# A change to a kernel

A Trainium2 kernel in raw Bass. Each change is traced through the code before it is run; then its result is given, and at the end why.

## The inputs

From the reference program:

~~~python
D_MODEL = 1024
BATCH = 1
SEQ = 512
DEPTH = 2
MIX_WIDTH = D_MODEL
ATTN_HEAD_DIM = 128
ATTN_HEADS = (MIX_WIDTH // 2) // ATTN_HEAD_DIM
ATTN_WIDTH = ATTN_HEADS * ATTN_HEAD_DIM
IDX_HEADS = 8
IDX_HEAD_DIM = 64
TOPK_MAX = 256
LRU_WIDTH = MIX_WIDTH - ATTN_WIDTH
LRU_BLOCKS = 8
LRU_BLOCK = LRU_WIDTH // LRU_BLOCKS
CONV_WIDTH = 4
LRU_C = 8.0
D_FF = 4 * D_MODEL
ROPE_THETA = 10000.0
Q_BLOCK = 128
LN_EPS = 1e-5
N_MOD = 6
SPLIT_SIZES = (ATTN_WIDTH, ATTN_WIDTH, ATTN_WIDTH,
               IDX_HEADS * IDX_HEAD_DIM, IDX_HEAD_DIM, IDX_HEADS,
               LRU_WIDTH, LRU_WIDTH)
IN_COLS = sum(SPLIT_SIZES)
kernel_name = "hymba_dsa_rglru_deepnorm_adaln"
~~~

The reference program's inputs, by name, type and shape:

~~~text
x: float32 [1, 512, 1024]
c: float32 [1, 1024]
positions: int32 [1, 512]
w_mod: float32 [2, 1024, 6144]
b_mod: float32 [2, 6144]
w_in: float32 [2, 1024, 3144]
conv_w: float32 [2, 4, 512]
conv_b: float32 [2, 512]
w_gate_a: float32 [2, 8, 64, 64]
b_gate_a: float32 [2, 512]
w_gate_x: float32 [2, 8, 64, 64]
b_gate_x: float32 [2, 512]
lru_lambda: float32 [2, 512]
g_attn_out: float32 [2, 512]
g_lru_out: float32 [2, 512]
w_out: float32 [2, 1024, 1024]
ln1_g: float32 [2, 1024]
ln1_b: float32 [2, 1024]
w_up: float32 [2, 1024, 4096]
w_down: float32 [2, 4096, 1024]
ln2_g: float32 [2, 1024]
ln2_b: float32 [2, 1024]
~~~

## The kernel

This version passes the check below. Parts that the changes do not touch are left out, as marked.

~~~python
import numpy as np
import concourse.bass as bass
from concourse import mybir
from contextlib import ExitStack
F32 = mybir.dt.float32
F32R = mybir.dt.float32r
I32 = mybir.dt.int32
ALU = mybir.AluOpType
ACT = mybir.ActivationFunctionType
AX_X = mybir.AxisListType.X
P = 128
DEPTH, D, T, DFF = 2, 1024, 512, 4096
DK = D // P
TT = T // P
HEADS, DH = 4, 128
IDX_HEADS, IDX_DH = 8, 64
# ... lines 17 to 19 left out
LT = LW // P
# ... lines 21 to 31 left out
for _name, _n in (("q", AW), ("k", AW), ("v", AW), ("qi", IDX_HEADS * IDX_DH), ("kiwi", IDX_DH + IDX_HEADS),
# ... lines 33 to 35 left out
KIWI = IDX_DH + IDX_HEADS
PRE = ["qi", "xr", "v", "k", "q", "yg", "out0", "out1"]
CHUNK = ["up0", "up1", "down0", "down1"]
NC = DFF // D
PAIRS = 4
GROUPS = len(PRE) + NC * len(CHUNK)
# ... lines 42 to 78 left out
_pre[6] = [f"idx{u}" for u in range(1, len(IDX), 2)] + [f"s{u}" for u in range(1, 16, 3)] + ["at1", "at3", "out12"]
# ... lines 80 to 85 left out
def uses_before(b, name, l, c=None):
    per = len(_pre[b]) + NC * len(_chunk[b]) + len(_post[b])
    if c is not None:
        return l * per + c * len(_chunk[b]) + (len(_pre[b]) + _chunk[b].index(name) + 1)
    if name in _post[b]:
        return l * per + (len(_pre[b]) + NC * len(_chunk[b]) + _post[b].index(name) + 1)
    return l * per + (_pre[b].index(name) + 1)
RING = 4
RING_TILES = [f"qi{m}" for m in range(4)] + ["kiwi", "kiwi_swapped"] + [n + str(m) for n in "vkq" for m in range(HEADS)]
def ring_of(name, m=""):
    return RING_TILES.index(f"{name}{m}") % RING
# ... lines 97 to 103 left out
def trunk_kernel(nc, A, out):
    ctx = ExitStack()
    with ctx:
# ... lines 107 to 133 left out
        qi = sb("qi_rot", [P, 4, T], F32, b_at)
# ... lines 135 to 163 left out
        cos_m, sin_m, cos_i, sin_i = (sb(n, [P, T]) for n in ("cos_m", "sin_m", "cos_i", "sin_i"))
# ... lines 165 to 180 left out
        ring = sb("turned_ring", [P, RING, T], F32, rope_at)
# ... lines 182 to 188 left out
        blk = sb("gate_blocks", [P, 2, LT, P])
        vecs = sb("vecs", [P, DEPTH, P])
        vec = sb("vec", [P, NV])
        ident = sb("ident", [P, P])
        ones_d = sb("ones_d", [P, P])
        csil = sb("csil", [P, DK])
        csil_w = sb("csil_window", [P, DK, 2 * MOD_ROWS - 1])
        quad_rows = sb("quad_rows", [P, MOD_ROWS])
        csil_d = sb("csil_d", [P, DK])
        mods = sb("mods", [P, 6 * DK])
        modn = sb("modn", [P, MODS_NEXT])
        gains = sb("gains", [P, 8, DK])
        small = sb("small", [P, 4, 16])
        wi = sb("wi", [P, TT, IDX_HEADS])
        best = sb("best", [P, 8])
        eps = sb("eps", [P, 1])
        stat = sb("stat", [P, 8, TT])
        neg_sp = sb("neg_sp", [P, LT])
        freq = sb("freq", [P, 2])
        spt = sb("spt", [P, 4, DEPTH, LT])
        negm, rsum, rinv = (small[:, n, :] for n in range(3))
        attn_ss, mix_var, mix_root = small[:, 3, 0:TT], small[:, 3, TT:TT + 2 * TT], stat[:, 4:6, :].rearrange("p a t -> p (a t)")
        banks = [ctx.enter_context(nc.psum_tensor(f"bank{b}", [P, T], F32)) for b in range(8)]
        def sem(name):
            return ctx.enter_context(nc.semaphore(name))
        full_s = [sem(f"bank_full{b}") for b in range(8)]
        free_s = [sem(f"bank_free{b}") for b in range(8)]
        raw_in = [sem(f"raw_in{s}") for s in range(PAIRS)]
        kiwi_in, kiwi_hi_s, kiwi_lo_s = sem("kiwi_in"), sem("kiwi_hi_done"), sem("kiwi_lo_done")
        hi_split, lo_split = sem("hi_split"), sem("lo_split")
        pair_used = sem("pair_used")
        lo_turn = sem("lo_turn")
        mod_in = [sem(f"mod_in{s}") for s in range(MR)]
        first_mod_in = [sem(f"first_mod_in{n}") for n in range(NEXT_PAIRS)]
        mods_out = sem("mods_out")
        mod_used = sem("mod_used")
        mod_rows_s, mods_turned = sem("mod_rows_out"), sem("mods_turned")
        mod_sum = sem("mod_sum")
        gate_in = sem("gate_in")
        xn_ready = sem("xn_ready")
        a_hi_s, a_lo_s = sem("a_hi_done"), sem("a_lo_done")
# ... lines 230 to 236 stand in the diff
        attn_max, mask_ready = sem("attn_max"), sem("mask_ready")
        attn_sq, root_diag_s = sem("attn_squared"), sem("root_roots_ready")
        lru_squared = sem("decay_squared")
        pv_done = sem("pv_done")
        sq_ready, sq_added = sem("squares_ready"), sem("squares_added")
        ln_sq_s, ln_q_s, ln_s_s = sem("ln_squared"), sem("ln_q_added"), sem("ln_s_added")
        var_done, root_done = sem("var_done"), sem("root_done")
        roots_ready = sem("roots_ready")
        loads_begun, turns_begun = sem("loads_begun"), sem("turns_begun")
        gains_ready, vec_ready = sem("gains_ready"), sem("vec_ready")
        dve_step = sem("dve_step")
        p_in_c, p_in_b, p_b, p_in_small, p_in_pos, p_const = sem("p_in_c"), sem("p_in_b_mod"), sem("p_b_mod_turned"), sem("p_in_small"), sem("p_in_pos"), sem("p_const")
        x_in = [sem(f"x_in{s}") for s in range(FIRST_STAGES)]
        p_c, x_turned = sem("p_c_turned"), sem("x_turned")
        first_rows_s, first_cols_s, first_gains = sem("first_rows_out"), sem("first_cols_turned"), sem("first_gains")
        p_pe, p_act, p_dve = sem("p_pe"), sem("p_act"), sem("p_dve")
        p_ang, p_sin = sem("p_angles"), sem("p_sines")
        y_turned = [sem(f"y_turned{b}") for b in range(8)]
        gb_in, y_centred, y_rooted, y_scaled, stored = (sem(n) for n in ("gb_in", "y_centred", "y_rooted", "y_scaled", "stored"))
        y_left, y_right = sem("y_left_out"), sem("y_right_out")
        class Chain:
            def __init__(self, eng, s):
                self.eng, self.s, self.n = eng, s, 0
            def __call__(self, ins):
                ins.then_inc(self.s, 1)
                self.n += 1
            def settle(self):
                if self.n:
                    self.eng.wait_ge(self.s, self.n)
            def restart(self):
                self.settle()
                if self.n:
                    self.eng.sem_clear(self.s)
                self.n = 0
        def layers(eng, body):
            for l in range(DEPTH):
                body(l)
        def chunks(eng, l, body):
            with eng.Fori(0, NC - 1) as c:
                body(l, c, False)
            body(l, NC - 1, True)
# ... lines 278 to 293 left out
        def load_first_mod(eng, s, half):
            col = half * D + s * 2 * P
            eng.dma_start(first_mod[2 * s + half][:, :, :], A["w_mod"][0, :, col:col + 2 * P]
                          .rearrange("(k p) n -> p k n", p=P)).then_inc(first_mod_in[2 * s + half], 16)
        @block.sync
        def _(sp):
# ... lines 300 to 307 left out
            for s in range(FIRST_STAGES):
# ... lines 309 to 314 left out
                load_in(0, "qi", s)
            def layer(l):
                for name in PRE[:6]:
                    for p in range(PAIRS):
                        if l or name != "qi":
                            load_in(l, name, p)
                    if name == "qi":
# ... lines 322 to 342 left out
            sp.wait_ge(full_s[7], uses_before(7, "up13", DEPTH - 1, NC - 1) + 1)
            for dst, name in ((g_last, "ln2_g"), (b_last, "ln2_b")):
                sp.dma_start(dst[:, :], A[name][DEPTH - 1:DEPTH, :].broadcast_to([P, D])).then_inc(gb_in, 16)
            def store(n, half):
                sp.dma_start(out[0, n * P:(n + 1) * P, half * T:(half + 1) * T],
                             ys[:, n, half * T:(half + 1) * T]).then_inc(stored, 16)
# ... lines 349 to 355 left out
        def _(pool):
# ... lines 357 to 372 left out
            gp.memset(blk[:, :, :, :], 0.0).then_inc(p_const, 1)
            gp.memset(eps[:, :], LN_EPS).then_inc(p_const, 1)
            pool.wait_ge(p_const, 7)
            def layer(l):
                pool.wait_ge(full_s[7], uses_before(7, "out13", l))
                for g, name in enumerate(("w_gate_a", "w_gate_x")):
                    for par in range(2):
                        pool.dma_start(blk[64 * par:64 * par + 64, g, :, 64 * par:64 * par + 64],
# ... lines 381 to 418 left out
                if l < DEPTH - 1:
                    with pool.Fori(0, NC - 1) as c:
# ... lines 421 to 428 left out
        def _(pe):
# ... lines 430 to 442 left out
            def first_strips(s):
# ... lines 444 to 446 left out
                for half in range(2):
                    pe.wait_ge(first_mod_in[2 * s + half], 16)
                    for kk in range(DK):
                        at = kk % QUADS * QUAD
                        last = mm(banks[7][at:at + MOD_ROWS, half * 2 * P:(half + 1) * 2 * P],
                                  csil_w[:, kk, MOD_ROWS - 1:2 * MOD_ROWS - 1], first_mod[2 * s + half][:, kk, :],
                                  start=(half == 0 and kk < QUADS), stop=(half == 1 and kk >= DK - QUADS))
# ... lines 454 to 468 left out
            def summed_pair(col, tiles, count):
                pe.wait_ge(mod_sum, count)
                for s in range(2):
                    last = mm(banks[7][:, col + s:col + s + 1], tiles[:, 0, s * P:(s + 1) * P], ones_d[:, 0:1],
                              start=True, stop=True)
                last.then_inc(mod_used, 1)
            def late_mod(l, n):
                if n == 0:
                    pe.wait_ge(free_s[7], uses_before(7, "out13", l))
                    pe.wait_ge(mods_out, l * (NC + 1) + 1)
# ... lines 479 to 543 left out
            def idx_scores(i, l, heads=range(IDX_HEADS)):
                pe.wait_ge(rope_done, l * 13 + 5)
# ... lines 546 to 548 left out
                for h in heads:
                    u = IDX.index((i, h))
                    b, rows = 5 + u % 2, slice(h % 2 * IDX_DH, (h % 2 + 1) * IDX_DH)
                    mm(banks[b][:, 0:(i + 1) * P], qi[rows, h // 2, i * P:(i + 1) * P],
# ... lines 553 to 558 left out
            def keep_busy(n, b=6):
                for _ in range(n):
                    mm(banks[b][:, :], ident_r[:, :], ident_r[:, :].unsqueeze(1).broadcast_to([P, TT, P]), start=True, stop=True)
            def turn_y(b, n, ms):
                for m in ms:
                    last = turn(banks[b][:, m % 4 * P:(m % 4 + 1) * P], x[:, m, n * P:(n + 1) * P], ident[:, :])
                return last
            def turn_left():
                for b in range(4):
                    pe.wait_ge(free_s[b], uses_before(b, f"down0{b}", DEPTH - 1, NC - 1) + 1)
                for n in range(TT):
                    turn_y(n, n, range(4)).then_inc(y_turned[n], 1)
            def last_norm(l, n):
                def add(col, src, first=False, stop=False):
                    for t in range(TT):
                        last = mm(banks[4][:, col + t:col + t + 1], src[:, t * P:(t + 1) * P], ones_d[:, 0:1],
                                  start=first and t == 0, stop=stop and t == TT - 1)
                    return last
                pe.wait_ge(ln_s_s, n)
                pe.wait_ge(free_s[4], uses_before(4, "sums_b", l))
                add(0, ln_s, first=True)
                pe.wait_ge(ln_q_s, n * (DK - 2) + 2)
                add(TT, ln_q)
                for b in (5, 6):
                    pe.wait_ge(free_s[b], uses_before(b, f"down1{b - 4}", l, NC - 1) + 1)
                for t in (1, 2):
                    turn_y(4 + t, t, range(4, DK - 1))
                pe.wait_ge(free_s[7], uses_before(7, "down13", l, NC - 1) + 1)
                add(0, x[:, DK - 1, :])
                pe.wait_ge(ln_sq_s, n * DK)
                add(TT, ln_sq[:, (DK - 1) % 2, :], stop=True).then_inc(full_s[4], 1)
                for t in (1, 2):
                    turn_y(4 + t, t, range(DK - 1, DK)).then_inc(y_turned[4 + t], 1)
                turn_y(7, 3, range(4, DK)).then_inc(y_turned[7], 1)
                pe.wait_ge(free_s[4], uses_before(4, "sums_b", l) + 1)
                turn_y(4, 0, range(4, DK)).then_inc(y_turned[4], 1)
            def layer_norm(l, tail, n):
                def add(col, src, first=False, stop=False):
                    for t in range(TT):
# ... lines 598 to 610 stand in the diff
                mm(banks[5][:, :], ones_d[:, :], ln_s[:, :], start=True, stop=True).then_inc(full_s[5], 1)
                pe.wait_ge(roots_ready, l * 3 + (3 if tail else 2))
                spread(4, "rb" + tail, l, stat[:, 3, :])
                keep_busy(LN_FILL)
            def layer(l):
                def turn_mods():
                    pe.wait_ge(mod_rows_s, l + 1)
                    pe.sem_inc(turns_begun, 1)
                    for t in range(TT):
                        last = mm(banks[7][:, t * MOD_ROWS:(t + 1) * MOD_ROWS], mod_rows[:, t * P:(t + 1) * P],
                                  quad_rows[:, :], start=True, stop=True)
                    last.then_inc(mods_turned, 1)
                if l == 0:
                    first_strips(0)
                    first_cols(0)
                    turn_vectors()
                    pe.wait_ge(p_act, 2)
                    group("qi", l, a_high, a_low, a_ready(l * 2 * DK), between={
                        at: (lambda f, s: lambda: f(s))(f, s) for s in range(1, FIRST_STAGES)
                        for at, f in ((8 * s - 8, first_strips), (8 * s - 6, first_cols))})
                    pe.wait_ge(p_const, 7)
                    late_mod(l, 0)
                else:
                    group("qi", l, a_high, a_low, a_ready(l * 2 * DK), between={HALF: lambda: late_mod(l, 0)})
                late_mod(l, 1)
                pe.wait_ge(kiwi_lo_s, l + 1)
                pe.wait_ge(free_s[4], uses_before(4, "kiwi", l))
                for kk in range(DK):
                    o = banks[4][0:KIWI, :]
                    mm(o, kiwi_hi[:, kk, :], a_hi[:, kk, :], start=(kk == 0), stop=False)
                    mm(o, kiwi_hi[:, kk, :], a_lo[:, kk, :], start=False, stop=False)
                    last = mm(o, kiwi_lo[:, kk, :], a_hi[:, kk, :], start=False, stop=(kk == DK - 1))
                last.then_inc(full_s[4], 1)
                def idx_pair(i, j):
                    return lambda: idx_scores(i, l, (2 * j, 2 * j + 1))
                def turn_v(m):
                    def run():
                        pe.wait_ge(free_s[m], uses_before(m, f"v{m}", l) + 1)
                        pe.wait_ge(free_s[4], uses_before(4, f"vt{m}", l))
                        for n in range(TT):
                            last = turn(banks[4][:, n * P:(n + 1) * P], ring[:, ring_of("v", m), n * P:(n + 1) * P], ident[:, :])
                        last.then_inc(full_s[4], 1)
                    return run
                def turn_wi():
                    pe.wait_ge(free_s[4], uses_before(4, "kiwi", l) + 1)
                    pe.wait_ge(free_s[4], uses_before(4, "wi", l))
                    for n in range(TT):
                        last = turn(banks[4][:, n * IDX_HEADS:(n + 1) * IDX_HEADS],
                                    ring[64:64 + IDX_HEADS, ring_of("kiwi"), n * P:(n + 1) * P],
# ... lines 660 to 673 left out
                def gate_pair(m):
                    def run():
                        pe.wait_ge(gate_in, l * 64 + 64)
                        pe.wait_ge(conv_done, l * LT + (m + 1))
                        for g, (b, name) in enumerate(((4, f"gr{m}"), (5, f"gi{m}"))):
                            pe.wait_ge(free_s[b], uses_before(b, name, l))
                            mm(banks[b][:, :], blk[:, g, m, :], xc[:, m, :], start=True, stop=True).then_inc(full_s[b], 1)
# ... lines 681 to 719 left out
                pe.wait_ge(rope_done, l * 13 + 13)
# ... lines 721 to 751 left out
                group("out1", l, mix_hi, mix_lo, nothing, order=OUT_ORDER, mods_before=l * (NC + 1) + 2, spaced=True)
                layer_norm(l, "", l * 2 + 1)
                def chunk(l, c, last):
# ... lines 755 to 762 left out
                    group("down1", l, b_high, b_low, nothing, c, spaced=last, between={HALF: turn_left} if last and l == DEPTH - 1 else None,
                          mods_before=l * (NC + 1) + c + 3 if l < DEPTH - 1 else None)
# ... lines 765 to 771 left out
        def _(act):
# ... lines 773 to 786 left out
            af(vecs[:, 0, 0:6 * DK], banks[1][:, 0:6 * DK], ACT.Copy).then_inc(p_act, 1)
            def vectors_out():
                act.wait_ge(p_pe, 1)
                act.wait_ge(first_gains, 2)
                for l in range(DEPTH):
                    last = af(vecs[:, l, 0:NV], banks[0][:, l * P:l * P + NV], ACT.Copy)
# ... lines 793 to 798 left out
                af(spt[:, 0, :, :], spt[:, 0, :, :], ACT.Exp, scale=-1.0).then_inc(p_sin, 1)
            def split_hi(name, l, p, c=None):
                g = group_at(name, l, c)
                act.wait_ge(raw_in[p], 16 * (g + 1))
                if p < PAIRS - 1:
                    act.wait_ge(pair_used, g * (PAIRS - 1) + (p + 1))
                elif name == "qi":
                    act.wait_ge(full_s[7], uses_before(7, "out13", l))
                elif name == "up0":
                    act.wait_ge(full_s[7], uses_before(7, "up13", l, c))
                else:
                    names = CHUNK if c is not None else PRE
                    prev = names[names.index(name) - 1]
                    b = bank_set(prev) + 3
                    act.wait_ge(full_s[b], uses_before(b, f"{prev}3", l, c) + 1)
                for src, hi, _ in pair_views(name, p):
                    last = af(hi, src, ACT.Copy)
                last.then_inc(hi_split, 1)
            def a_tile(l, blk, kk):
                n = l * 2 * DK + (blk * DK + kk)
                g, b = gains[:, 4 * blk, kk:kk + 1], gains[:, 4 * blk + 1, kk:kk + 1]
                act.wait_ge(xn_ready, n + 1)
                act.wait_ge(a_lo_s, n + 1)
                if kk:
                    af(full[:, kk % 2, :], x[:, kk, :], ACT.Identity, bias=b, scale=g)
                af(a_hi[:, kk, :], x[:, kk, :], ACT.Identity, bias=b, scale=g).then_inc(a_hi_s, 1)
            def first_stage(s):
                act.wait_ge(mod_used, 2 * s + 2)
                if s >= 2:
                    act.wait_ge(first_cols_s, s - 1)
                af(first_rows[:, s % 2, :], banks[7][:, :], ACT.Copy).then_inc(first_rows_s, 1)
                split_hi("qi", 0, s)
                act.wait_ge(first_gains, 2 * s + 2)
                for kk in (2 * s, 2 * s + 1):
                    src, g, b = banks[5 + kk % 2][:, :], gains[:, 0, kk:kk + 1], gains[:, 1, kk:kk + 1]
                    act.wait_ge(x_turned, kk + 1)
                    act.wait_ge(a_lo_s, kk + 1)
                    af(full[:, kk % 2, :], src, ACT.Identity, bias=b, scale=g)
# ... lines 837 to 844 stand in the diff
                for p in range(PAIRS - 1):
                    split_hi(nxt, l, p, c if nc_ is None else nc_)
                takeout()
                split_hi(nxt, l, PAIRS - 1, c if nc_ is None else nc_)
            def ln_squares(l, base, ms, name, c=None):
                for m in ms:
                    b = bank_set(name) + m % 4
                    act.wait_ge(free_s[b], uses_before(b, f"{name}{m % 4}", l, c) + 1)
                    if m:
                        act.wait_ge(ln_q_s, base * (DK - 2) + m)
                    af(ln_sq[:, m % 2, :] if m else ln_q[:, :], x[:, m, :], ACT.Square).then_inc(ln_sq_s, 1)
            def root(n):
                act.wait_ge(var_done, n)
                af(stat[:, 2, :], stat[:, 2, :], ACT.Sqrt).then_inc(root_done, 1)
            def layer(l):
                if l == 0:
                    for s in range(FIRST_STAGES):
                        first_stage(s)
                        if s == 0:
                            vectors_out()
                        if s == 1:
                            lambdas()
                        if s == 2:
                            act.wait_ge(p_ang, 1)
                            for dst, src in ((sin_m, 0), (sin_i, 1), (cos_m, 2), (cos_i, 3)):
                                af(dst[:, :], ang[:, src, :], ACT.Sin).then_inc(p_sin, 1)
                else:
                    act.wait_ge(gains_ready, l * 2 + 1)
                    for kk in range(DK):
                        a_tile(l, 0, kk)
                        if kk == 1:
                            split_hi("qi", l, 2)
                        if kk == 3:
# ... lines 878 to 885 stand in the diff
                        return
                    if t < 4:
                        act.wait_ge(rope_done, l * 13 + (t + 1))
                    elif t < 6:
                        act.wait_ge(rope_done, l * 13 + 5)
                        act.wait_ge(full_s[4], uses_before(4, "wi", l) + 1)
                    elif t < 6 + HEADS:
                        act.wait_ge(full_s[4], uses_before(4, f"vt{t - 6}", l) + 1)
                    else:
                        act.wait_ge(rope_done, l * 13 + (t - 4))
                def rope_tile(name, dst, m, scale=1.0, half=64):
                    r = ring_of(name, m)
                    act.wait_ge(full_s[m], uses_before(m, f"{name}{m}", l) + 1)
                    af(dst, banks[m][:, :], ACT.Copy, scale=scale)
                    ring_free(name, m)
                    for at in range(0, P, 2 * half):
                        af(ring[at:at + half, r, :], banks[m][at + half:at + 2 * half, :], ACT.Copy, scale=scale)
# ... lines 903 to 910 stand in the diff
                ring_free("kiwi_swapped")
                act.wait_ge(full_s[4], uses_before(4, "kiwi", l) + 1)
                af(ring[0:KIWI, ring_of("kiwi"), :], banks[4][0:KIWI, :], ACT.Copy)
                af(ring[0:32, ring_of("kiwi_swapped"), :], banks[4][32:64, :], ACT.Copy)
                af(ring[32:64, ring_of("kiwi_swapped"), :], banks[4][0:32, :], ACT.Copy).then_inc(free_s[4], 1)
                def xr_out():
                    for m in range(LT):
                        act.wait_ge(full_s[m], uses_before(m, f"xr{m}", l) + 1)
                        af(xr[:, m, CONV - 1:], banks[m][:, :], ACT.Copy).then_inc(free_s[m], 1)
                def idx_relu(i, heads=range(IDX_HEADS)):
                    if (i, heads[0]) == IDX[0]:
                        act.wait_ge(a_lo_s, l * 2 * DK + (DK + 2))
                    for h in heads:
                        u = IDX.index((i, h))
                        b = 5 + u % 2
                        act.wait_ge(full_s[b], uses_before(b, f"idx{u}", l) + 1)
                        act.wait_ge(idx_acc, l * len(IDX) + (u + 1))
                        af(rel[:, u % 2, 0:(i + 1) * P], banks[b][:, 0:(i + 1) * P], ACT.Relu).then_inc(free_s[b], 1)
                split_hi("v", l, 0)
# ... lines 930 to 939 stand in the diff
                    for m in range(LT):
                        act.wait_ge(full_s[m], uses_before(m, f"yg{m}", l) + 1)
                        af(yg[:, m, :], banks[m][:, :], ACT.Gelu_apprx_tanh).then_inc(free_s[m], 1)
                def v_out_first():
                    for m in range(HEADS):
                        ring_free("v", m)
                        act.wait_ge(full_s[m], uses_before(m, f"v{m}", l) + 1)
                        af(ring[:, ring_of("v", m), :], banks[m][:, :], ACT.Copy).then_inc(free_s[m], 1)
                def vt_out(m):
                    act.wait_ge(full_s[4], uses_before(4, f"vt{m}", l) + 1)
                    af(v[:, :, m * DH:(m + 1) * DH], banks[4][:, :].rearrange("p (t d) -> p t d", t=TT),
                       ACT.Copy).then_inc(free_s[4], 1)
                for p in range(PAIRS - 1):
                    idx_relu(2 + p // 2, range(p % 2 * 4, p % 2 * 4 + 4))
                    split_hi("k", l, p)
                idx_relu(3, range(4, 8))
                v_out_first()
                split_hi("k", l, PAIRS - 1)
                for p in range(PAIRS):
                    for m in ((0, 1), (2,), (3,), ())[p]:
                        vt_out(m)
                    if p < PAIRS - 1:
                        split_hi("q", l, p)
                def k_out():
                    for m in range(HEADS):
                        rope_tile("k", k[:, m, :], m)
                k_out()
                split_hi("q", l, PAIRS - 1)
                def q_out():
                    for m in range(HEADS):
                        rope_tile("q", q[:, m, :], m, SCALE)
                def gate_out(m):
                    for b, name, dst, bias in ((4, "gr", th, "b_gate_a"), (5, "gi", gi, "b_gate_x")):
                        act.wait_ge(full_s[b], uses_before(b, f"{name}{m}", l) + 1)
                        af(dst[:, m, :], banks[b][:, :], ACT.Sigmoid, bias=vcol(bias, m)).then_inc(free_s[b], 1)
                split_hi("yg", l, 0)
                gate_out(0)
                gate_out(1)
                split_hi("yg", l, 1)
# ... lines 979 to 998 left out
                def probs_turned(u):
# ... lines 1000 to 1009 left out
                    af(probs_t[:, u % 2, 0:n], banks[b][:, 0:n], ACT.Copy).then_inc(free_s[b], 1)
                def attn_squares(i):
                    b = i % 2
                    act.wait_ge(free_s[b], uses_before(b, f"o{i}", l) + 1)
                    af(ring[:, i, :], an[:, i, :], ACT.Square, accum_out=attn_ss[:, i:i + 1]).then_inc(attn_sq, 1)
# ... lines 1015 to 1036 left out
                def lru_high(m):
                    act.wait_ge(m_full, l * LT + (m + 2))
                    af(lru_hi[:, m, :], xc[:, m, :], ACT.Copy).then_inc(b_hi_s, 1)
                def attn_high(i):
                    b = 5 + i % 2
                    act.wait_ge(free_s[b], uses_before(b, f"at{i}", l) + 1)
                    af(attn_hi[:, :, i * P:(i + 1) * P], by_head(at_full[:, i % 2, :]), ACT.Copy).then_inc(b_hi_s, 1)
# ... lines 1044 to 1051 left out
                af(mod_rows[:, :], banks[7][:, :], ACT.Copy).then_inc(mod_rows_s, 1)
# ... lines 1053 to 1068 left out
                scale_residual(1)
                def chunk(l, c, last):
                    def hidden(j):
                        def hi(t):
                            act.wait_ge(ff_sq, l * (NC * DK) + c * DK + (2 + t + 1))
                            if t == 0:
                                act.wait_ge(full_s[7], uses_before(7, "up13", l, c))
                            af(b_hi[:, t, :], ffsq[:, t % 2, :], ACT.Copy).then_inc(b_hi_s, 1)
                        def run():
                            for m in range(4):
# ... lines 1079 to 1081 left out
                                act.wait_ge(ff_sq, l * (NC * DK) + c * DK + (t + 1))
# ... lines 1083 to 1092 left out
                    else:
                        base = l * 2 + 1
                        slot(l, "down1", lambda: ln_squares(l, base, range(4), "down0", c), c)
                        if l < DEPTH - 1:
                            split_hi("qi", l + 1, 0)
                            split_hi("qi", l + 1, 1)
# ... lines 1099 to 1109 left out
        def _(ve):
            v_ = nc.vector
            step = Chain(ve, dve_step)
            tt, ts, stt = v_.tensor_tensor, v_.tensor_scalar, v_.scalar_tensor_tensor
# ... lines 1114 to 1126 left out
            step(tt(quad_rows[:, :], ident[:, 0:MOD_ROWS], ident[:, QUAD:QUAD + MOD_ROWS], ALU.add))
            for j in range(2, QUADS):
                step.settle()
                step(tt(quad_rows[:, :], quad_rows[:, :], ident[:, j * QUAD:j * QUAD + MOD_ROWS], ALU.add))
            step.settle()
            ve.wait_ge(p_sin, 1)
            tt(csil[:, :], csil[:, :], banks[4][:, 0:DK], ALU.mult).then_inc(p_dve, 1)
# ... lines 1134 to 1136 left out
            def lambdas():
# ... lines 1138 to 1145 left out
                step(tt(z, z, e, ALU.mult))
                step.settle()
                step(tt(z2, z, z, ALU.mult))
# ... lines 1149 to 1160 left out
            def next_gains(l_next, g_prev, b_prev):
                at, _ = VEC["b_mod"]
                step(tt(modn[:, :], modn[:, :], vecs[:, l_next, at:at + MODS_NEXT], ALU.add))
                step.settle()
                fold_gains(0, modn[:, 0:DK], modn[:, DK:2 * DK], g_prev, b_prev)
            def fold_gains(blk, shift, scale, g, b):
                G, B, RG, RB = (gains[:, 4 * blk + n, :] for n in range(4))
# ... lines 1168 to 1172 left out
                tt(B, B, shift, ALU.add).then_inc(gains_ready, 1)
            def weigh(tiles):
                step(ts(tiles[:, 0, :], tiles[:, 0, :], csil_d[:, 0:1], None, ALU.mult))
                for kk in range(1, DK):
                    step.settle()
                    ins = stt(tiles[:, 0, :], tiles[:, kk, :], csil_d[:, kk:kk + 1], tiles[:, 0, :], ALU.mult, ALU.add)
# ... lines 1179 to 1210 left out
            def split_lo(name, l, p, c=None):
# ... lines 1212 to 1215 left out
                for src, hi, lo in pair_views(name, p):
                    last = tt(lo, src, hi.bitcast(F32), ALU.subtract)
                last.then_inc(lo_split, 1)
            def center(kk):
                step(tt(x[:, kk, :], x[:, kk, :], banks[5][:, :], ALU.subtract))
            def norm_tile(kk):
                step.settle()
                tt(x[:, kk, :], x[:, kk, :], banks[4][:, :], ALU.mult).then_inc(xn_ready, 1)
            def first_full(l, blk):
                g, b = gains[:, 4 * blk, 0:1], gains[:, 4 * blk + 1, 0:1]
                ve.wait_ge(gains_ready, l * 2 + blk + 1)
                ve.wait_ge(xn_ready, l * 2 * DK + blk * DK + 1)
                step(ts(full[:, 0, :], x[:, 0, :], g, b, ALU.mult, ALU.add))
            def norms(l, blk, split, at):
                norm_tile(0)
                first_full(l, blk)
                step.settle()
                a_lo_tile(l, blk, 0)
                norm_tile(1)
                for kk in range(2, DK):
                    center(kk)
                    norm_tile(kk)
                    a_lo_tile(l, blk, kk - 1)
                    if kk in at:
                        split(at.index(kk))
                norms_done(l * 2 * DK + blk * DK + DK)
                a_lo_tile(l, blk, DK - 1)
# ... lines 1243 to 1246 left out
            def a_lo_tile(l, blk, kk):
                ve.wait_ge(a_hi_s, l * 2 * DK + (blk * DK + kk + 1))
                tt(a_lo[:, kk, :], full[:, kk % 2, :], a_hi[:, kk, :].bitcast(F32), ALU.subtract).then_inc(a_lo_s, 1)
            def first_stage(s):
# ... lines 1251 to 1253 left out
                tt(gains[:, 1, 2 * s:2 * s + 2], banks[4][:, col:col + 2], vecs[:, 0, at + 2 * s:at + 2 * s + 2],
# ... lines 1255 to 1257 left out
                split_lo("qi", 0, s)
                for kk in (2 * s, 2 * s + 1):
                    a_lo_tile(0, 0, kk)
            def ln_stats(l, tail, n):
                ve.wait_ge(full_s[4], uses_before(4, "sums" + tail, l) + 1)
                v_.tensor_copy(stat[:, 0:2, :].rearrange("p a t -> p (a t)"), banks[4][:, 0:2 * TT]).then_inc(free_s[4], 1)
                ve.wait_ge(free_s[4], uses_before(4, "sums" + tail, l) + 1)
                step(tt(stat[:, 2, :], stat[:, 0, :], stat[:, 0, :], ALU.mult))
                step.settle()
                step(tt(stat[:, 2, :], stat[:, 1, :], stat[:, 2, :], ALU.subtract))
# ... lines 1268 to 1271 left out
                ve.wait_ge(full_s[5], uses_before(5, "mb" + tail, l) + 1)
                center(0)
                center(1)
                ve.wait_ge(full_s[4], uses_before(4, "rb" + tail, l) + 1)
# ... lines 1276 to 1280 left out
            def ln_sum(l, name, m, c=None):
# ... lines 1282 to 1285 left out
                else:
                    step.settle()
                    ins = tt(ln_s[:, :], ln_s[:, :], x[:, m, :], ALU.add)
                    if m == (DK - 2 if name == "down1" and l == DEPTH - 1 else DK - 1):
                        ins.then_inc(ln_s_s, 1)
                    else:
                        step(ins)
            def slot(l, nxt, work, c=None, nc_=None):
                cn = c if nc_ is None else nc_
                for p in range(PAIRS - 1):
                    split_lo(nxt, l, p, cn)
                    work[p]()
                split_lo(nxt, l, PAIRS - 1, cn)
            def none():
                pass
            def layer(l):
                if l == 0:
                    ve.wait_ge(p_act, 1)
                    first_stage(0)
                    angles_turns()
                    first_stage(1)
                    angles_reduced()
                    first_stage(2)
                    lambdas()
                    first_stage(3)
                    ve.sem_inc(mods_out, 1)
                    ve.sem_inc(gains_ready, 1)
                    ve.wait_ge(p_const, 7)
                    step.restart()
                else:
                    norms(l, 0, lambda n: split_lo("qi", l, n + 2), (3, 5))
                step(v_.memset(xr[:, :, 0:CONV - 1], 0.0))
                step(v_.tensor_copy(vec[:, :], vecs[:, l, 0:NV]))
                ve.wait_ge(kiwi_hi_s, l + 1)
                tt(kiwi_lo[:, :, :], kiwi_raw[:, :, :], kiwi_hi[:, :, :].bitcast(F32), ALU.subtract).then_inc(kiwi_lo_s, 1)
                step.settle()
                step(ts(neg_sp[:, :], vcol("lru_lambda", 0, LT), -1.0, None, ALU.mult))
                step.settle()
                ve.sem_inc(vec_ready, 1)
                def rope(name, m, dst, cos, sin):
                    swapped = ring[:, ring_of(name, m), :]
                    ve.wait_ge(free_s[m], uses_before(m, f"{name}{m}", l) + 1)
                    step(tt(swapped, swapped, sin[:, :], ALU.mult))
# ... lines 1329 to 1337 stand in the diff
                step(tt(straight[0:64], straight[0:64], cos_i[0:64, :], ALU.mult))
                step(tt(swapped[0:64], swapped[0:64], sin_i[0:64, :], ALU.mult))
                step.settle()
                tt(ki[0:64, :], straight[0:64], swapped[0:64], ALU.add)
                tt(ki[64:P, :], straight[0:64], swapped[0:64], ALU.add).then_inc(rope_done, 1)
                def idx_add(i, heads):
                    if (i, heads[0]) == IDX[0]:
                        ve.wait_ge(free_s[4], uses_before(4, "wi", l) + 1)
                    for h in heads:
                        u = IDX.index((i, h))
                        b = 5 + u % 2
                        n = (i + 1) * P
                        ve.wait_ge(free_s[b], uses_before(b, f"idx{u}", l) + 1)
                        if h:
                            ve.wait_ge(idx_acc, l * len(IDX) + (2 + u))
                        stt(acc_of(i), rel[:, u % 2, 0:n], wi[:, i, h:h + 1],
                            acc_of(i) if h else causal[:, (TT - 1 - i) * P:TT * P], ALU.mult, ALU.add).then_inc(idx_acc, 1)
                rounds = [0]
                per = TOPK // 8
                def topk(upto):
                    for r in range(rounds[0], upto):
                        i = 1 + r // per
                        if r % per == 0:
                            ve.wait_ge(idx_acc, l * len(IDX) + (2 + i * IDX_HEADS))
                            ve.sem_inc(dve_step, 1)
                            step.n += 1
                        step.settle()
                        step(v_.max(best[:, :], acc_of(i)))
                        step.settle()
                        step(v_.match_replace(acc_of(i), best[:, :], acc_of(i), TAKEN))
                        if r % per == per - 1:
                            step.settle()
                            ts(mask_of(i), acc_of(i), TAKEN, -MASKED, ALU.not_equal, ALU.mult).then_inc(mask_ready, 1)
                    rounds[0] = max(rounds[0], upto)
                def masks():
                    ve.wait_ge(conv_done, l * LT + LT)
                    step(v_.tensor_copy(ident_r[:, :], ident[:, :]))
                    step.settle()
                    ts(mask_0[:, :], causal[:, (TT - 1) * P:], -BIG, -MASKED, ALU.is_equal, ALU.mult).then_inc(mask_ready, 1)
# ... lines 1377 to 1420 left out
                def lru_gated(m):
                    ve.wait_ge(free_s[5], uses_before(5, f"gi{m}", l) + 1)
                    ve.wait_ge(conv_done, l * LT + (m + 1))
                    step(tt(xc[:, m, :], xc[:, m, :], gi[:, m, :], ALU.mult))
# ... lines 1425 to 1428 left out
                def lru_scan(m):
                    ve.wait_ge(lru_sqrt, l * LT + (m + 1))
                    step(tt(th[:, m, :], th[:, m, :], xc[:, m, :], ALU.mult))
# ... lines 1432 to 1434 left out
                    tt(xc[:, m, :], gi[:, m, :], yg[:, m, :], ALU.mult).then_inc(lru_out, 1)
                def k_out():
                    for m in range(HEADS):
                        rope("k", m, k[:, m, :], cos_m, sin_m)
                def q_out():
                    for m in range(HEADS):
                        rope("q", m, q[:, m, :], cos_m, sin_m)
# ... lines 1442 to 1455 left out
                def attn_tile(i):
# ... lines 1457 to 1462 left out
                    tt(by_head(an[:, i, :]), by_head(banks[b][:, :]), rinv[:, us].unsqueeze(2).broadcast_to([P, HEADS, DH]),
                       ALU.mult).then_inc(free_s[b], 1)
                for u in range(len(UNITS)):
# ... lines 1466 to 1474 left out
                    if 11 <= u < 11 + LT - 1:
# ... lines 1476 to 1479 left out
                        tt(sq_l[:, 0, :], sq_l[:, 0, :], sq_l[:, m, :], ALU.add).then_inc(sq_added, 1)
# ... lines 1481 to 1506 left out
                def lru_low(m):
                    ve.wait_ge(b_hi_s, l * (5 * DK) + (m + 1))
                    tt(lru_lo[:, m, :], xc[:, m, :], lru_hi[:, m, :].bitcast(F32), ALU.subtract).then_inc(b_lo_s, 1)
                def attn_merge(i):
# ... lines 1511 to 1514 left out
                    tt(by_head(at_full[:, i % 2, :]), by_head(banks[b][:, :]),
                       vcol("g_attn_out", 0, HEADS).unsqueeze(2).broadcast_to([P, HEADS, P]), ALU.mult).then_inc(free_s[b], 1)
                def attn_low(i):
                    ve.wait_ge(b_hi_s, l * (5 * DK) + (LT + i + 1))
                    tt(attn_lo[:, :, i * P:(i + 1) * P], by_head(at_full[:, i % 2, :]),
# ... lines 1520 to 1549 left out
                def late_mods():
                    at, _ = VEC["b_mod"]
                    ve.wait_ge(mods_turned, l + 1)
                    tt(mods[:, MODS_NEXT:].rearrange("p (r t) -> p r t", t=TT),
                       banks[7][:, 0:MODS_LATE].rearrange("p (t r) -> p r t", t=TT),
                       vec[:, at + MODS_NEXT:at + 6 * DK].rearrange("p (r t) -> p r t", t=TT), ALU.add).then_inc(mods_out, 1)
                    ve.wait_ge(mods_out, l * (NC + 1) + 2)
# ... lines 1557 to 1572 left out
                def chunk(l, c, last):
                    def hidden(j):
                        b0 = l * (5 * DK) + c * DK + DK
                        def lo(t):
                            ve.wait_ge(b_hi_s, b0 + (t + 1))
                            tt(b_lo[:, t, :], ffsq[:, t % 2, :], b_hi[:, t, :].bitcast(F32), ALU.subtract).then_inc(b_lo_s, 1)
                        def run():
                            for m in range(4):
# ... lines 1581 to 1585 left out
                                tt(ffsq[:, t % 2, :], relu[:, t % 2, :], relu[:, t % 2, :], ALU.mult).then_inc(ff_sq, 1)
# ... lines 1587 to 1618 left out
                    else:
                        slot(l, "down0", (*early, hidden(1)), c)
                        slot(l, "down1", (none, none, down_first), c)
                        if l < DEPTH - 1:
                            ve.wait_ge(mods_out, (l + 1) * (NC + 1) + 1)
                            next_gains(l + 1, vcol("ln2_g", 0, DK), vcol("ln2_b", 0, DK))
                            split_lo("qi", l + 1, 0)
                            split_lo("qi", l + 1, 1)
# ... lines 1627 to 1636 left out
            step(tt(stat[:, 2, :], stat[:, 0, :], stat[:, 0, :], ALU.mult))
            step.settle()
            step(tt(stat[:, 2, :], stat[:, 1, :], stat[:, 2, :], ALU.subtract))
# ... lines 1640 to 1648 left out
            def right_scale(k):
                n = RIGHT_ORDER[k]
                ve.wait_ge(y_centred, k + 1)
                tt(ys[:, n, T:2 * T], banks[4 + n][:, :], g_last[:, T:2 * T], ALU.mult).then_inc(y_scaled, 1)
# ... lines 1653 to 1668 left out
def rope_frequencies():
    out = np.zeros((P, 2), np.float32)
    for col, (dim, per) in enumerate(((DH, 64), (IDX_DH, 32))):
# ... lines 1672 to 1688 left out
~~~

## The check

Each version is built for the chip and then run in the instruction-level simulator with its race detector on. The run must end, and the outputs must be finite and agree with the reference within bounds. A version can fail by a data race, a semaphore race, a deadlock, NaN or inf, wrong values, a read of memory that it has not written, or a refusal by the build. The simulator fills memory that was never written with NaN and refuses most reads of bytes that still belong to an earlier tile.

## Change 1, to the kernel above

~~~diff
--- before.py
+++ after.py
@@ -230,7 +230,7 @@
         x_scaled = sem("x_scaled")
         m_full, b_hi_s, b_lo_s = sem("merged_full"), sem("b_hi_done"), sem("b_lo_done")
         ff_sq = sem("ff_squared")
-        rope_done = sem("rope_done")
+        rope_done, qi_cos = sem("rope_done"), sem("qi_by_cosine")
         idx_acc = sem("idx_accumulated")
         decay_done = sem("decay_done")
         conv_done, lru_exp, lru_m, lru_sqrt, lru_out = (sem(n) for n in ("conv_done", "lru_exp", "lru_m", "lru_sqrt", "lru_out"))
@@ -598,13 +598,15 @@
                         last = mm(banks[4][:, col + t:col + t + 1], src[:, t * P:(t + 1) * P], ones_d[:, 0:1],
                                   start=first and t == 0, stop=stop and t == TT - 1)
                     return last
+                pe.wait_ge(free_s[6], uses_before(6, "down12", l, NC - 1) + 1 if tail else uses_before(6, "out12", l) + 1)
+                keep_busy(2)
                 pe.wait_ge(ln_q_s, n * (DK - 2) + 2)
                 pe.wait_ge(free_s[4], uses_before(4, "sums" + tail, l))
                 add(TT, ln_q, first=True)
-                pe.wait_ge(free_s[6], uses_before(6, "down12", l, NC - 1) + 1 if tail else uses_before(6, "out12", l) + 1)
                 keep_busy(3)
                 pe.wait_ge(ln_s_s, n)
                 add(0, ln_s)
+                keep_busy(2)
                 pe.wait_ge(ln_sq_s, n * DK)
                 add(TT, ln_sq[:, (DK - 1) % 2, :], stop=True).then_inc(full_s[4], 1)
                 pe.wait_ge(free_s[5], uses_before(5, "mb" + tail, l))
@@ -837,8 +839,8 @@
                     af(a_hi[:, kk, :], src, ACT.Identity, bias=b, scale=g).then_inc(a_hi_s, 1)
                 for kk in (2 * s, 2 * s + 1):
                     af(x[:, kk, :], banks[5 + kk % 2][:, :], ACT.Copy, scale=ALPHA).then_inc(x_scaled, 1)
-            def scale_residual(blk):
-                for kk in range(DK):
+            def scale_residual(blk, tiles=range(DK)):
+                for kk in tiles:
                     af(x[:, kk, :], x[:, kk, :], ACT.Identity, bias=gains[:, 4 * blk + 3, kk:kk + 1],
                        scale=gains[:, 4 * blk + 2, kk:kk + 1]).then_inc(x_scaled, 1)
             def slot(l, nxt, takeout, c=None, nc_=None):
@@ -878,8 +880,6 @@
                             split_hi("qi", l, 3)
                 act.wait_ge(kiwi_in, 16 * (l + 1))
                 af(kiwi_hi[:, :, :], kiwi_raw[:, :, :], ACT.Copy).then_inc(kiwi_hi_s, 1)
-                if l:
-                    scale_residual(0)
                 def ring_free(name, m=""):
                     t = RING_TILES.index(f"{name}{m}") - RING
                     if t < 0:
@@ -903,8 +903,15 @@
                         last = af(ring[at + half:at + 2 * half, r, :], banks[m][at:at + half, :], ACT.Copy, scale=scale)
                     last.then_inc(free_s[m], 1)
                 def qi_out():
+                    half = IDX_DH // 2
                     for m in range(4):
-                        rope_tile("qi", qi[:, m, :], m, half=IDX_DH // 2)
+                        r = ring_of("qi", m)
+                        act.wait_ge(qi_cos, l * 4 + (m + 1))
+                        ring_free("qi", m)
+                        for at in range(0, P, 2 * half):
+                            af(ring[at:at + half, r, :], banks[m][at + half:at + 2 * half, :], ACT.Copy)
+                            last = af(ring[at + half:at + 2 * half, r, :], banks[m][at:at + half, :], ACT.Copy)
+                        last.then_inc(free_s[m], 1)
                 act.wait_ge(vec_ready, l + 1)
                 slot(l, "xr", qi_out)
                 ring_free("kiwi")
@@ -930,10 +937,17 @@
                 act.wait_ge(full_s[4], uses_before(4, "wi", l) + 1)
                 af(wi[:, :, :].rearrange("p t h -> p (t h)"), banks[4][:, 0:TT * IDX_HEADS], ACT.Copy,
                    scale=IDX_HEADS ** -0.5).then_inc(free_s[4], 1)
+                def scale_some(n):
+                    if l:
+                        scale_residual(0, range(2 * n, 2 * n + 2))
+                scale_some(0)
                 split_hi("v", l, 1)
+                scale_some(1)
                 idx_relu(1, range(0, 4))
                 split_hi("v", l, 2)
+                scale_some(2)
                 idx_relu(1, range(4, 8))
+                scale_some(3)
                 xr_out()
                 split_hi("v", l, PAIRS - 1)
                 def yg_out():
@@ -1329,9 +1343,21 @@
                     step(tt(dst, dst, cos[:, :], ALU.mult))
                     step.settle()
                     tt(dst, dst, swapped, ALU.add).then_inc(rope_done, 1)
+                def qi_cosine(m):
+                    ve.wait_ge(full_s[m], uses_before(m, f"qi{m}", l) + 1)
+                    tt(qi[:, m, :], banks[m][:, :], cos_i[:, :], ALU.mult).then_inc(qi_cos, 1)
+                def qi_sine(m):
+                    swapped = ring[:, ring_of("qi", m), :]
+                    ve.wait_ge(free_s[m], uses_before(m, f"qi{m}", l) + 1)
+                    step(tt(swapped, swapped, sin_i[:, :], ALU.mult))
+                    step.settle()
+                    ve.wait_ge(qi_cos, l * 4 + (m + 1))
+                    tt(qi[:, m, :], qi[:, m, :], swapped, ALU.add).then_inc(rope_done, 1)
                 def qi_out():
                     for m in range(4):
-                        rope("qi", m, qi[:, m, :], cos_i, sin_i)
+                        qi_cosine(m)
+                    for m in range(4):
+                        qi_sine(m)
                 slot(l, "xr", (none, none, qi_out))
                 ve.wait_ge(free_s[4], uses_before(4, "kiwi", l) + 1)
                 straight, swapped = ring[:, ring_of("kiwi"), :], ring[:, ring_of("kiwi_swapped"), :]
~~~

### Trace

1. Hunks in diff order.
 - One new semaphore, `qi_cos`.
 - `layer_norm` on PE: the `free_s[6]` wait moves to the front. `keep_busy(2)` is added before the `ln_q` sums and again after `add(0, ln_s)`. These touch bank 6 and `ident_r`.
 - `scale_residual` takes a tile list.
 - The early `scale_residual(0)` for l=1 is removed from ACT.
 - ACT `qi_out` no longer copies the straight tile to `qi`. It waits on `qi_cos` and writes only the two swapped halves to `ring`.
 - ACT calls `scale_some(0..3)` among the "v" splits and `idx_relu(1, ...)`.
 - DVE `qi_out` becomes four `qi_cosine` then four `qi_sine`, touching banks 0-3, `cos_i`, `sin_i`, `ring` and `qi`.

2. `qi_cos` counts. `qi_cosine(m)` adds 1 each for m=0..3: 1,2,3,4 in layer 0 and 5,6,7,8 in layer 1. ACT waits `l * 4 + (m + 1)`: 1..4, then 5..8. DVE waits the same values in `qi_sine`. Only DVE increments, and nothing printed clears it (`restart` clears `dve_step` only). Tile m's increment is the one that reaches its threshold, because DVE is strict FIFO. No other increment can meet the wait.

3. Can PE, DVE and ACT meet on one PSUM bank? `ve.wait_ge(full_s[m], uses_before(m, f"qi{m}", l) + 1)` puts the DVE read after PE's group. ACT copies from bank m only after `act.wait_ge(qi_cos, l * 4 + (m + 1))`, which the DVE instruction posts on completion. The Trainium skill's PSUM page says even two reads from different engines on one bank and quadrant collide, so this wait matters. DVE at m=1 while ACT is at m=0 uses different banks. PE rewrites bank m for "xr" only after `last.then_inc(free_s[m], 1)`. That increment follows ACT's own `qi_cos` wait, so the DVE read is covered too. Each of the four ACT pieces comes before `last` in ACT order.

4. Does the dropped `full_s[m]` wait on ACT lose an order for `ring`? ACT writes slot m after `qi_cos`, whose producer waited for `full_s[m]`, so the PE order still holds through DVE. `ring_free("qi", m)` computes t = m-4, negative, and takes the `if t < 0` return. Then "kiwi" gets t=0 and waits `rope_done` 1 in layer 0 or 14 in layer 1. "kiwi_swapped" waits 2 or 15. The four `qi_sine` adds supply 1..4 and the kiwi add supplies 5. With 4 for k and 4 for q, the total stays 13.

5. `qi` changes writer, and lies at `b_at`, a reused region. Is an earlier ACT or PE access left unordered against the DVE write? PE accesses precede `full_s[m]` in PE order. ACT work of the stage before is covered because the qi matmuls need all `a_hi` tiles. In layer 0 the last of these come from `first_stage(3)`, after ACT has read `ang` for the sines in stage 2. In layer 1 they follow all `a_tile` calls. The later `kiwi_hi` copy is covered by `ve.wait_ge(kiwi_hi_s, l + 1)`. ACT's splits of "xr" pairs 0..2 precede the DVE low splits, which run before `qi_out` in `slot`. The overlay layout is left out, but these edges cover each printed ACT access made before the former straight copy.

6. Is `cos_i` written before `qi_cosine(0)`? The four `ACT.Sin` calls precede `first_stage(3)` on ACT. DVE's own `first_stage(3)` waits through `a_lo_tile(0, 0, 7)` on `a_hi_s` 8. Both `cos_i` and `sin_i` are complete by then. Layer 1 only reads them.

7. Data dependencies inside `qi_sine`. `free_s[m]` covers both swapped halves. `step(tt(swapped, swapped, sin_i...))` followed by `step.settle()` covers the product. `ve.wait_ge(qi_cos, l * 4 + (m + 1))` covers the cosine product; the skill's VectorE page says that its drain does not make a same-engine read safe. The add then raises `rope_done`. `idx_scores` waits `l * 13 + 5`, after all four. The result is straight·cos + swapped·sin as before. Halves of 32 map 0:32↔32:64 and 64:96↔96:128, unchanged. Operands are one PSUM and one SBUF fp32 input, all starting at partition 0: legal, and not a quadrant mismatch.

8. Can the three engines lock? DVE runs `split_lo` p=0,1,2 for "xr", then cosines 0..3, sines 0..3, then `split_lo` p=3. ACT runs `split_hi` 0,1,2, then its `qi_out`, then `split_hi` 3. DVE's pair 2 needs only ACT's pair 2, issued before ACT waits on `qi_cos`. Cosine 3 needs `full_s[3]` for qi3, part of the group before "xr", so it needs none of banks 0-3 freed for "xr". Sine m needs ACT's tile m, and ACT's tile m needs only cosine m. The internals of `group` are left out, yet the old ACT `qi_out` needed the same four full signals at the same place. No cycle appears.

9. The residual scaling in layer 1. Tiles are range(0,2), (2,4), (4,6), (6,8): eight calls, each once, adding 8 to `x_scaled` as before. In layer 0 `if l:` skips them and `first_stage` supplies its 8. Reads of unscaled x are `a_tile` on ACT, earlier in order, and DVE's `first_full` for tile 0, plus the norm writes that `xn_ready` covers. Is `first_full` done before the rewrite? `a_tile(l, 0, 1)` and later wait on `a_lo_s`, whose low tile 0 follows `first_full` and its settle. The move makes the write later still.

10. Could the delayed scaling meet changed gains or a consumer that came first? Blk 0 uses gains rows 2 and 3. The printed blk 0 rewrite is `next_gains(l + 1, ...)`, guarded by `l < DEPTH - 1`, so it does not run in layer 1. The residual adds that consume x are left out. They belong to the out groups, and all eight scalings stand before ACT's `xr_out`, whose `free_s` signals precede everything later. The scaling has no wait of its own, so it only delays ACT's later work, such as `idx_relu`, `xr_out` and the splits.

11. PE `layer_norm`. The wait on `free_s[6]` for "out12" or "down12" now precedes the first `keep_busy(2)`, so bank 6 has been taken out before PE overwrites it. Might the takeout need something PE posts between the old and new positions? The skipped-over lines are the `ln_q_s` and `free_s[4]` waits and `add(TT, ln_q, first=True)`. None increments a semaphore; the first signal is `full_s[4]` after the last add. Hence no new cycle.

12. Do the extra fillers disturb the open sums in bank 4? The filler between `add(0, ln_s)` and the last `add(TT, ...)` writes bank 6 with start=True. By the skill's PSUM page, `first_mm` clears bits only in its own bank, so bank 4's partial sums survive. `ident_r` was already read by `keep_busy(3)` in this stretch and by `keep_busy(LN_FILL)` after it. For the first LN its DVE write in `masks()` is long past. The new earliest read still follows `free_s[6]` of "out12", behind the whole attention.

13. Weighing. No printed line yields a fault. The riskiest new access is ACT's read of bank m right after the DVE cosine read. `act.wait_ge(qi_cos, l * 4 + (m + 1))` closes it, and the `qi` write by DVE is closed by `full_s[m]`. What remains is the unseen overlay and the unseen x consumers, neither showing a broken edge. The forecast is a pass.

Verdict before the run: it passes the check (chance of passing: 88 in 100).

### Result

The version passed the check. It also gave the right result on a Trainium2 chip.

## Why change 1 passed

A near version failed with a data race:

~~~text
PsumBankConflict: PSUM bank conflict (core 0): DVE READ(bank0) and the earlier Activation READ(bank0) both use PSUM bank 0, partitions 0-31, and nothing orders them: the earlier instruction is Activation instruction #63 and engine DVE is only synchronized with Activation instructions through #61.
Prior Instruction I-6299 : ACT Activation out=[dt.float32@turned_ring_112_set+65536:[[2048, 32], [1, 512]]] in=[dt.float32@bank0_set:[[512, 32], [1, 512]], 0, 1, 0] func=ActivationFunctionType.Copy 
[cut]
~~~

From that version to this one:

~~~diff
--- before.py
+++ after.py
@@ -907,10 +907,8 @@
                     for m in range(4):
                         r = ring_of("qi", m)
-                        act.wait_ge(full_s[m], uses_before(m, f"qi{m}", l) + 1)
+                        act.wait_ge(qi_cos, l * 4 + (m + 1))
                         ring_free("qi", m)
                         for at in range(0, P, 2 * half):
                             af(ring[at:at + half, r, :], banks[m][at + half:at + 2 * half, :], ACT.Copy)
-                            if at:
-                                act.wait_ge(qi_cos, l * 4 + (m + 1))
                             last = af(ring[at + half:at + 2 * half, r, :], banks[m][at:at + half, :], ACT.Copy)
                         last.then_inc(free_s[m], 1)
@@ -1357,8 +1355,7 @@
                     tt(qi[:, m, :], qi[:, m, :], swapped, ALU.add).then_inc(rope_done, 1)
                 def qi_out():
-                    qi_cosine(0)
                     for m in range(4):
-                        if m < 3:
-                            qi_cosine(m + 1)
+                        qi_cosine(m)
+                    for m in range(4):
                         qi_sine(m)
                 slot(l, "xr", (none, none, qi_out))
~~~

The easiest place to break is PSUM banks 0-3 after the qi group. DVE now reads bank m for the cosine product, and ACT reads it for the swapped halves. The skill's PSUM page says any two engines on one bank and 32-partition quadrant collide, reads against reads included, and the message enforces that rule.

Here ACT starts tile m only after `act.wait_ge(qi_cos, l * 4 + (m + 1))`. Only the DVE multiply of bank m posts that count, on completion. ACT's `free_s[m]` then follows both reads, so PE's next write to the bank is ordered as well.

The near version waited on `full_s[m]` and placed the `qi_cos` wait inside `if at:`, just before the last copy. At `at` = 0 both ACT copies ran with nothing ordering them against `qi_cosine(0)`, which itself waited only for `full_s[0]`. The message names such a copy: it reads bank0 partitions 0-31 and writes 32 partitions of `turned_ring` from offset 65536, which is 32 rows of 2048. That is the second copy at `at` = 0, ahead of the late wait. Moving the wait to the head of the tile removes the pair.

In the kernel before the change, DVE did not read banks 0-3 for qi at all; only ACT did.

The trace in hindsight. The forecast was right. Step 3 decided it, naming read against read and the `qi_cos` wait. Step 9 is false in "`a_tile(l, 0, 1)` and later wait on `a_lo_s`, whose low tile 0 follows `first_full`". The wait `l * 2 * DK + (DK + 2)` after 8 low tiles in layer 0 shows the count starts 2 ahead, so layer 1 begins at 18. `a_tile(1, 0, 1)` waits for 18, already met; `a_tile(1, 0, 2)`, waiting for 19, is the first to need low tile 0. The conclusion survives, since the scaling comes after all tiles. Steps 5, 8 and 10 leaned on the left-out overlay, `group` and x consumers. The pass shows the checker found no fault there.

To carry over. When a change makes a second engine read a PSUM bank that another engine also reads, check that a completion wait stands before the first access to each shared quadrant, not only before the last one.
